# A hybrid transformer block: attention, state-space mixing, cross-attention and gated feed-forward

A Trainium2 kernel in Tile, and a series of changes to it. Each change is traced through the code, then its result is given.

The kernel runs one block over 1024 tokens of width 1024, phase by phase, each phase opening pools on an `ExitStack` and closing most of them at its end. Most matrix products split each fp32 operand into a `hi` and a `lo` part and sum three products in PSUM, and many of the large ones combine quarter matrices in a seven-product Winograd scheme. ScalarE and Pool write the `hi` parts, mostly the Vector engine writes the `lo` parts, and SP issues the DMAs, with intermediates such as `gu_d` and `x3_d` kept in DRAM. In the last phase `q5`, three `group` calls and two single-pass loops accumulate the down projection into `yac`, which is then normalised, scaled by `gpost` and added to rows of `x3_d`. The framework derives semaphore waits from the recorded tile accesses, and a slot is freed only after all accessors of its tile.

## The inputs

The reference program's inputs, by name, type and shape:

~~~text
x: float32 [1, 1024, 1024]
mem: float32 [1, 256, 1024]
g_pre_mix: float32 [1, 1024]
w_in: float32 [1, 1024, 10272]
conv_w: float32 [1, 4, 3072]
conv_b: float32 [1, 3072]
dt_bias: float32 [1, 32]
a_log: float32 [1, 32]
d_skip: float32 [1, 32]
g_ssm_norm: float32 [1, 2048]
w_br_att: float32 [1, 1024, 1024]
w_br_ssm: float32 [1, 2048, 1024]
w_mix_out: float32 [1, 1024, 1024]
g_post_mix: float32 [1, 1024]
g_pre_xa: float32 [1, 1024]
g_mem: float32 [1, 1024]
w_xq: float32 [1, 1024, 1024]
w_xkv: float32 [1, 1024, 2048]
w_xo: float32 [1, 1024, 1024]
g_post_xa: float32 [1, 1024]
g_pre_ffn: float32 [1, 1024]
w_gu: float32 [1, 1024, 5632]
w_down: float32 [1, 2816, 1024]
g_post_ffn: float32 [1, 1024]
~~~

## The kernel

This version passes the check below. Parts that the changes do not touch are left out, as marked.

~~~python
from contextlib import ExitStack
import concourse.bass as bass
import concourse.tile as tile
from concourse import mybir
from concourse.masks import make_identity
from concourse._compat import with_exitstack
F32 = mybir.dt.float32
F32R = mybir.dt.float32r
BF16 = mybir.dt.bfloat16
AF = mybir.ActivationFunctionType
ALU = mybir.AluOpType
PSUM = bass.MemoryType.PSUM
DRAM = bass.MemoryType.DRAM
P = 128
S = 1024
D = 1024
KT = D // P
NCH = S // P
HALF = 512
EPS = 1e-6
C_Q, C_K, C_V, C_Z = 0, 1024, 2048, 3072
C_X, C_DT, C_GA = 5120, 8192, 8224
NH, HD = 16, 64
NG, GH = 4, 8
FFN = 2816
NF = FFN // P
ML = 256
@with_exitstack
def hybrid_block(ctx, tc, a, out, dbg=None):
    nc = tc.nc
    V, A, G, T = nc.vector, nc.scalar, nc.gpsimd, nc.tensor
    def pool(stack, name, bufs=1, space=None, side=None):
        kw = {} if space is None else {"space": space}
        if side is not None:
            kw["side"] = side
        if space is not DRAM:
            kw["reuse_waits"] = "tile"
        return stack.enter_context(tc.tile_pool(name=name, bufs=bufs, **kw))
    uid = [0]
    def mk(pl, shape, dt, tag, bufs=None):
        uid[0] += 1
        kw = {} if bufs is None else {"bufs": bufs}
        return pl.tile(shape, dt, tag=tag, name=f"{tag}_{uid[0]}", **kw)
    dram = pool(ctx, "scratch", 1, DRAM)
    def scr(name, shape, dt=F32):
        return dram.tile(shape, dt, tag=name, name=name)
# ... lines 47 to 65 left out
    def hi_sb(o, i, eng=None):
        if eng is None:
            turn[0] += 1
            eng = "pa"[turn[0] % 2]
        if eng == "p":
            G.tensor_scalar(o, i, 1.0, 0.0, ALU.mult, ALU.add)
        elif eng == "v":
            V.tensor_copy(o, i)
        else:
            A.activation(o, i, AF.Copy)
    def lo_of(o, i, hi, eng=V):
        eng.tensor_tensor(o, i, hi.bitcast(F32), ALU.subtract)
    def mm3(ps, sh, sl, mh, ml, start, stop):
        first = T.matmul(ps, sh, mh, start=start, stop=False)
        T.matmul(ps, sh, ml, start=False, stop=False)
        T.matmul(ps, sl, mh, start=False, stop=stop)
        return first
    def load_split(wp, src, shape, rb=3, eng=None):
        raw = mk(wp, shape, F32, "wraw", bufs=rb)
        nc.sync.dma_start(raw, src)
        hi = mk(wp, shape, F32R, "whi")
        lo = mk(wp, shape, F32R, "wlo")
        hi_sb(hi, raw, eng)
        lo_of(lo, raw, hi)
        return hi, lo
    def colblock(w, c0, n=P):
        return w[:, c0:c0 + n].rearrange("(k p) f -> p k f", p=P)
# ... lines 93 to 109 left out
    with tc.tile_pool(name="ps_prm", bufs=2, space=PSUM) as pp:
# ... lines 111 to 115 left out
    def pcol(nm, k):
        c = P + rows[nm] + k
        return prmT[:, c:c + 1]
    def cw(t, f):
        return prmT[:, t * 24 + f:t * 24 + f + 1]
# ... lines 121 to 125 left out
    def rstd_of(ms):
        r = mk(stats, [P, 1], F32, "rstd")
        G.tensor_scalar(r, ms, EPS, None, ALU.add)
        G.tensor_tensor(r, r, mhalf, ALU.pow)
        return r
    def pre_norm(psp, xt, yt, gbc, outs):
        ms = mk(stats, [P, 1], F32, "ms")
        A.activation(yt, xt, AF.Square, scale=D ** -0.5, accum_out=ms)
        V.scalar_tensor_tensor(yt, xt, rstd_of(ms), gbc, ALU.mult, ALU.mult)
        for kh, (hi, lo) in enumerate(outs):
# ... lines 136 to 139 left out
            V.tensor_tensor(lo, pt, hi.bitcast(F32), ALU.subtract)
    def load_gain(pl, nm):
        t = mk(pl, [P, D], F32, nm)
        nc.sync.dma_start(t, a[nm][0].partition_broadcast(P))
        return t
    def winograd_weights(rawp, sfp, swp, loads, pool_ops=0):
        r0 = mk(rawp, [P, 4, 2, P], F32, "wr")
        r1 = mk(rawp, [P, 4, 2, P], F32, "wr")
        for r, kh in ((r0, 0), (r1, 1)):
            for dst, s in loads(r, kh):
                nc.sync.dma_start(dst, s)
        a11, a21, a12, a22 = r0[:, :, 0], r0[:, :, 1], r1[:, :, 0], r1[:, :, 1]
        s1, s2, s3, s4 = [mk(sfp, [P, 4, P], F32, "sf") for _ in range(4)]
        G.tensor_tensor(s1, a21, a22, ALU.add)
        G.tensor_tensor(s2, s1, a11, ALU.subtract)
        G.tensor_tensor(s3, a11, a21, ALU.subtract)
        G.tensor_tensor(s4, a12, s2, ALU.subtract)
        ws = []
        both = {}
        for i in ((6, 0, 1, 2, 3, 4, 5) if pool_ops else range(7)):
            both[i] = mk(swp, [P, 2, 4, P], F32R, "sw")
        for i, t in enumerate((a11, s1, s2, a12, s3, s4, a22)):
            w = both[i][:, 0], both[i][:, 1]
            on_pool = i < pool_ops
            hi_sb(w[0], t, "p" if on_pool else "a")
            lo_of(w[1], t, w[0], G if on_pool else V)
            ws.append(w)
        return ws
    def issue_behind(ins, mark):
        tc.add_manual_dep(ins.ins, mark.ins.name,
                          mybir.DependencyInfo(mybir.DependencyClass.NoSync, mybir.DependencyReason.DATA), reason="order")
    def acc3(ps, w, b, first, last):
        for k in range(4):
            T.matmul(ps, w[0][:, k, :], b[0][:, k, :], start=first and k == 0, stop=False, skip_group_check=True)
            T.matmul(ps, w[0][:, k, :], b[1][:, k, :], start=False, stop=False, skip_group_check=True)
            T.matmul(ps, w[1][:, k, :], b[0][:, k, :], start=False, stop=last and k == 3, skip_group_check=True)
    def winograd_pair(psp, ws, hb, y):
        wa11, ws1, ws2, wa12, ws3, ws4, wa22 = ws
        pa_, pc_ = mk(psp, [P, HALF], F32, "mm"), mk(psp, [P, HALF], F32, "mm")
        acc3(pa_, wa11, hb["b11"], True, False)
        A.activation(y[0][0], pa_, AF.Copy)
        acc3(pc_, ws1, hb["t1"], True, False)
        A.activation(y[1][1], pc_, AF.Copy)
        acc3(pa_, ws2, hb["t2"], False, False)
        A.activation(y[0][1], pa_, AF.Copy)
        pb_ = mk(psp, [P, HALF], F32, "mm")
        acc3(pb_, wa12, hb["b21"], True, True)
        V.tensor_tensor(y[0][0], y[0][0], pb_, ALU.add)
        acc3(pa_, ws3, hb["t3"], False, False)
        V.tensor_tensor(y[1][1], y[1][1], pa_, ALU.add)
        acc3(pc_, ws4, hb["b22"], False, True)
        V.tensor_tensor(y[0][1], y[0][1], pc_, ALU.add)
        acc3(pa_, wa22, hb["t4"], False, True)
        return pa_
    HB = ("b11", "b21", "b22", "t1")
    HT = ("t2", "t3", "t4")
    LATE_GATES = 4
    with ExitStack() as pa:
# ... lines 198 to 204 left out
        def block(r0, c0):
            ts = []
            for j in range(2):
                t = mk(rp, [P, 2, HALF], F32, "zr")
                nc.sync.dma_start(t, w_in[r0 + j * 256:r0 + (j + 1) * 256, c0:c0 + HALF].rearrange("(k p) f -> p k f", p=P))
                ts.append(t)
            return ts
        def blocks(c0):
            return block(0, c0), block(0, c0 + HALF), block(512, c0 + HALF), block(512, c0)
# ... lines 214 to 222 left out
            def load_x(c):
                xts[c] = mk(t4, [P, D], F32, "x4")
                nc.sync.dma_start(xts[c], x_in[c * P:(c + 1) * P, :])
# ... lines 226 to 232 left out
            def normed(c, eng):
                xt = xts[c]
                junk = mk(mt4, [P, D], BF16, "junk")
                ms = mk(stats, [P, 1], F32, "ms")
                A.activation(junk, xt, AF.Square, scale=D ** -0.5, accum_out=ms)
                eng.scalar_tensor_tensor(xt, xt, rstd_of(ms), gx, ALU.mult, ALU.mult)
                return xt
            def turned(yt, kh):
                pt = mk(psp, [P, 4, P], F32, "tr", bufs=6)
                for k in range(4):
                    T.transpose(pt[:, k, :], yt[:, (kh * 4 + k) * P:(kh * 4 + k + 1) * P], ident)
                return pt
# ... lines 245 to 248 left out
                def put(nm, t, eng=V):
                    hi, lo = (x[:, :, cs] for x in hb[nm])
                    A.activation(hi, t, AF.Copy)
                    eng.tensor_tensor(lo, t, hi.bitcast(F32), ALU.subtract)
                    return hi, lo
# ... lines 254 to 286 left out
        with ExitStack() as p1:
# ... lines 288 to 292 left out
            def put_z(c, i, x):
                if c % 2 == 0:
                    two["t"] = mk(op, [P, S], F32, "zo")
                sg = two["t"][:, c % 2 * HALF:(c % 2 + 1) * HALF]
                A.activation(sg, x, AF.Sigmoid)
                V.tensor_tensor(sg, x, sg, ALU.mult)
                nc.sync.dma_start(zs_d[c * P:(c + 1) * P, i * HALF:(i + 1) * HALF], sg)
            def put_v(c, i, x):
                vt = mk(op, [P, 8, P], F32R, "zo")
                xv = x.rearrange("p (h d) -> p h d", d=HD)
                A.activation(vt[:, :, 0:HD], xv, AF.Copy)
                V.tensor_tensor(vt[:, :, HD:P], xv, vt[:, :, 0:HD].bitcast(F32), ALU.subtract)
                nc.sync.dma_start(v_d[i][c * P:(c + 1) * P, :], vt.rearrange("p h d -> p (h d)").bitcast(F32))
            def token_major(j, c0, put, i0):
                a11, a21, a22, a12 = raw0 if j == 0 else blocks(c0)
                banks = ["ma", "mb"][::1 if j % 2 == 0 else -1]
                def both(fn):
                    for q in range(2):
                        fn(q)
                def product(ps, ts, nm, first, last):
                    bh, bl = hb[nm]
                    ws = []
# ... lines 315 to 327 left out
                def bank(x):
                    return [mk(psp, [P, HALF], F32, banks[x]) for _ in range(4)]
# ... lines 330 to 332 left out
                E_ = V if j == 0 else G
# ... lines 334 to 356 left out
                for c in range(4):
                    w.append(mk(kp, [P, HALF], F32, "zk"))
                    V.tensor_tensor(w[c], u[c], pb_[c], ALU.add)
                product(pb_, s4, "b22", False, True)
                for c in range(4):
                    V.tensor_tensor(w[c], w[c], pa_[c], ALU.add)
# ... lines 363 to 376 left out
        dtp = pool(ph, "dtp", side="right")
        dtm = mk(dtp, [P, NCH, 32], F32, "dtm")
        acm = mk(dtp, [P, NCH, 32], F32, "acm")
        nacm = mk(dtp, [P, NCH, 32], F32, "nacm")
        eam = mk(dtp, [P, NCH, 32], F32, "eam")
        wm = mk(dtp, [P, NCH, 32], F32, "wm")
        cdm = mk(dtp, [P, NCH, 32], F32, "cdm")
        with ExitStack() as p1:
            rp = pool(p1, "xraw", 3, side="right")
# ... lines 386 to 391 left out
            def adjacent(c0):
                def loads(r, kh):
                    yield r.rearrange("p k b f -> p k (b f)"), w_in[kh * 512:(kh + 1) * 512, c0:c0 + 2 * P].rearrange("(k p) f -> p k f", p=P)
                return loads
            pend = []
            def tail(f, acc):
                dst = xs_d[f // 4][:, (f % 4) * P:(f % 4 + 1) * P] if f < 16 else bt_d[f - 16]
                for half in range(2):
                    pt = mk(ps1, [P, HALF], F32, "tr")
# ... lines 401 to 407 left out
            def conv(f, y):
# ... lines 409 to 416 left out
                if f >= 20:
                    nc.sync.dma_start(cf_d[f - 20], acc)
                else:
                    pend.append((f, acc))
            def gate(f, y):
                A.activation(y, y, AF.Sigmoid)
                nc.sync.dma_start(g_d[f * P:(f + 1) * P, :], y)
# ... lines 424 to 434 left out
            gts = [(C_GA + f * P, f, gate) for f in range(0, 16 - LATE_GATES, 2)]
            order = [(-(-(i + 0.5) / len(l)), n, j) for n, l in enumerate((jobs, gts)) for i, j in enumerate(l)]
            order = [t[2] for t in sorted(order, key=lambda t: t[:2])]
            order.remove(gts[-1])
            order.append(gts[-1])
            def dt_chain():
                aneg = mk(cp, [P, 1], F32, "aneg")
# ... lines 442 to 444 left out
                QT = S // 4
# ... lines 446 to 486 left out
                A.activation(cdm, cdm, AF.Exp)
            for i, j in enumerate(order):
                if i == 6:
                    dt_chain()
                pair(*j, 3 if i == 0 else 0)
            while pend:
                tail(*pend.pop(0))
            b12 = tuple(mk(hp_, [P, 4, HALF], F32R, "t1" + s) for s in "hl")
            for i in range(2):
                nc.sync.dma_start(b12[i].bitcast(F32), hb_d[i])
            quarters = [[hb["b11"], b12], [hb["b21"], hb["b22"]]]
            def hT(k, half):
                return tuple(t[:, k % 4, :] for t in quarters[k // 4][half])
        pa2.close()
        with ExitStack() as p2:
# ... lines 502 to 517 left out
            PIN = 8
            FQ = 1
            def dense(c0, evac):
                st = {}
                def first():
                    st["w"] = load_split(wp, colblock(w_in, c0), [P, KT, P], 1)
                def part(half, kk):
# ... lines 525 to 534 left out
                    return run
                return [first] + [part(half, kk) for half in range(2) for kk in range(KT // FQ)]
            heads = {}
            def qk_proj(hp):
# ... lines 539 to 564 left out
            def gate_proj(gi):
                def ev(ps, half):
                    gt = mk(t2, [P, HALF], F32, "gt")
                    A.activation(gt, ps, AF.Sigmoid)
                    nc.sync.dma_start(g_d[gi * P:(gi + 1) * P, half * HALF:(half + 1) * HALF], gt)
                return dense(C_GA + gi * P, ev)
            def scores(h, half, tb, betas):
                def run():
                    hd = heads[h]
                    b = half * 4 + tb
                    L = (b + 1) * P
                    beta = mk(bp, [P, (half + 1) * HALF], F32, f"beta{half}")
                    nb = mk(nbp, [P, S], F32, "nb")
                    betas.append(beta)
                    for s0 in range(0, L, HALF):
                        s1 = min(L, s0 + HALF)
                        ps = mk(psc, [P, HALF], F32, "sc")[:, :s1 - s0]
                        T.matmul(ps, hd["q"][:, b * P:(b + 1) * P], hd["kh"][:, s0:s1], start=True, stop=False)
                        marks.append(T.matmul(ps, hd["q"][:, b * P:(b + 1) * P], hd["kl"][:, s0:s1], start=False, stop=True))
                        A.activation(nb[:, s0:s1], ps, AF.Sigmoid, scale=-(HD ** -0.5))
                        A.activation(beta[:, s0:s1], ps, AF.Sigmoid, scale=HD ** -0.5)
# ... lines 586 to 590 left out
            LAG = 3
            def values(h, half, betas):
                st = {}
                ni = 4 * (half + 1)
                def tr(i):
                    if i == 0:
                        if half == 0:
                            vt = mk(vp, [P, NCH, P], F32R, "v")
                            nc.sync.dma_start(vt.bitcast(F32), v_d[h // 8][:, (h % 8) * P:(h % 8 + 1) * P].rearrange("(c p) d -> p c d", p=P))
                            heads[h]["v"] = vt
# ... lines 601 to 609 left out
                def av(i):
# ... lines 611 to 614 left out
                    T.matmul(po[:, off:], vt[:, i, :], wh[:, off:], start=i == 0, stop=False)
                    marks.append(T.matmul(po[:, off:], vt[:, i, :], wl[:, off:], start=False, stop=i == ni - 1))
                    if i == ni - 1:
                        hp, j = h // 2, h % 2
# ... lines 619 to 626 left out
                def step(i):
                    def run():
                        if i < ni:
                            tr(i)
                        if i >= LAG:
                            av(i - LAG)
                    return run
                return [step(i) for i in range(ni + LAG)]
            def interleave(*lists):
                items = []
                for n, (l, a0, a1) in enumerate(lists):
                    for i, f in enumerate(l):
                        items.append((a0 + (a1 - a0) * (i + 0.5) / len(l), n, f))
                for _, _, f in sorted(items, key=lambda t: t[:2]):
                    f()
            def qk_quanta(hp):
                if hp >= NH // 2:
                    return [[]] * 4
                q, k = qk_proj(hp)
                n = KT // FQ + 1
                return [q[:n], q[n:] + k[:1], k[1:n], k[n:]]
# ... lines 648 to 650 left out
            NM = 2 * NH
# ... lines 652 to 655 left out
            for m in range(NM):
                h, half = m // 2, m % 2
                hp, r = m // 4, m % 4
                s1 = [scores((m + 1) // 2, (m + 1) % 2, tb, betas[m + 1]) for tb in range(4)] if m + 1 < NM else []
                if r == 3:
                    nxt = qk_quanta(hp + 2)
# ... lines 662 to 669 left out
    with ExitStack() as p3:
# ... lines 671 to 677 left out
        def bc(t, c, g, n=HD):
            return t[:, c, g * GH:(g + 1) * GH].unsqueeze(2).to_broadcast([P, GH, n])
        def v3(t, n=HD):
            return t.rearrange("p (h d) -> p h d", d=n)
        grp = {}
        chk = {}
        def open_group(g):
            d = grp[g] = {}
            d["gng"] = mk(gb, [P, HALF], F32, "gng")
            nc.sync.dma_start(d["gng"], a["g_ssm_norm"][0][g * HALF:(g + 1) * HALF].partition_broadcast(P))
        def prep(n):
            g, c = divmod(n, NCH)
            if c == 0:
                open_group(g)
# ... lines 692 to 701 left out
            pm = mk(ps, [P, P], F32, "pm")
            marks.append(T.matmul(pm, bfm, cfm, start=True, stop=True))
            cb = mk(sm, [P, P], F32, "cb")
            A.activation(cb, pm, AF.Copy)
# ... lines 706 to 711 left out
            if c > 0:
# ... lines 713 to 715 left out
                lo_of(cl, cfm, ch)
            if c < NCH - 1:
                btm = mk(sm, [P, P], F32, "btm")
                nc.sync.dma_start(btm, bt_d[g][rows_, :])
# ... lines 720 to 729 left out
        def states(n):
            g, c = divmod(n, NCH)
            d, gd = chk[n], grp[g]
            if c == NCH - 1:
                return
            pst_ = mk(ps, [P, HALF], F32, "pst")
            marks.append(mm3(pst_, d["bh"], d["bl"], d["xwh"], d["xwl"], True, True))
            state = mk(gb, [P, HALF], F32, "state")
            if c == 0:
                A.activation(state, pst_, AF.Copy)
            else:
                G.tensor_tensor(v3(state), v3(gd["state"]), bc(cdm, c, g), ALU.mult)
                V.tensor_tensor(state, state, pst_, ALU.add)
# ... lines 743 to 748 left out
        def outp(n):
            g, c = divmod(n, NCH)
            d, gd = chk[n], grp[g]
            rows_ = slice(c * P, (c + 1) * P)
# ... lines 753 to 763 left out
            pd = mk(ps, [P, 2 * HALF], F32, "pd")
            marks.append(T.matmul(pd[:, HALF:HALF + 96], seg[:, GH - 1, :], xc[:, HALF - 96:], start=True, stop=True))
            for h in range(GH - 1):
                T.matmul(pd[:, h * HD:h * HD + 96], seg[:, h, :], xc[:, h * HD:h * HD + 96], start=True, stop=True)
            V.tensor_tensor(y[:, HALF - HD:], xs[:, HALF - HD:], pd[:, HALF + 32:HALF + 96], ALU.add)
            V.tensor_tensor(y[:, :HALF - HD], xs[:, :HALF - HD], pd[:, :HALF - HD], ALU.add)
            G.tensor_tensor(y, y, zs, ALU.mult)
            junk = mk(t2, [P, HALF], BF16, "junk", bufs=2)
            ms = mk(stats, [P, 1], F32, "ms")
            A.activation(junk, y, AF.Square, scale=float(HALF) ** -0.5, accum_out=ms)
            V.scalar_tensor_tensor(y, y, rstd_of(ms), gd["gng"], ALU.mult, ALU.mult)
        def flip(n):
            g, c = divmod(n, NCH)
            half, ci = divmod(c, 4)
            gd = grp[g]
# ... lines 779 to 790 left out
        def branch(g, half, f):
# ... lines 792 to 801 left out
            if g == 0:
                A.activation(acc[f][:, sl], pb, AF.Copy)
            else:
                V.tensor_tensor(acc[f][:, sl], acc[f][:, sl], pb, ALU.add)
        mh = mk(ot, [P, KT, ML], F32R, "oth")
# ... lines 807 to 810 left out
        def memory(m):
            xt = mk(wp, [P, D], F32, "wraw", bufs=3)
            nc.sync.dma_start(xt, a["mem"][0][m * P:(m + 1) * P, :])
            junk = mk(wp, [P, D], F32, "wlo")
            ms = mk(stats, [P, 1], F32, "ms")
            A.activation(junk, xt, AF.Square, scale=D ** -0.5, accum_out=ms)
            V.scalar_tensor_tensor(xt, xt, rstd_of(ms), gm, ALU.mult, ALU.mult)
            for kh in range(2):
                pt = mk(ps, [P, 4, P], F32, "mm", bufs=2)
                for k in range(4):
                    T.transpose(pt[:, k, :], xt[:, (kh * 4 + k) * P:(kh * 4 + k + 1) * P], ident)
                ks, cs = slice(kh * 4, kh * 4 + 4), slice(m * P, (m + 1) * P)
                A.activation(mh[:, ks, cs], pt, AF.Copy)
                V.tensor_tensor(mlo[:, ks, cs], pt, mh[:, ks, cs].bitcast(F32), ALU.subtract)
        def mem_quanta():
            st = {}
            def kload(f):
                def run():
                    st["w", f] = load_split(wp, colblock(a["w_xkv"][0], f * P), [P, KT, P], 3, "a")
                return run
# ... lines 831 to 844 left out
            def vload(n, kk):
                def run():
                    src = a["w_xkv"][0][kk * 256:(kk + 1) * 256, D + n * HALF:D + (n + 1) * HALF].rearrange("(k p) f -> p k f", p=P)
                    st["v", n, kk] = load_split(wp, src, [P, 2, HALF], 3, "a")
                return run
# ... lines 850 to 868 left out
            yield loads[1]
            for i, ps_ in enumerate(parts):
                if i + 2 < len(loads):
                    yield loads[i + 2]
# ... lines 873 to 876 left out
        NQ = len(mq)
        def mem_work(upto):
            while mq and NQ - len(mq) < upto:
                mq.pop(0)()
        MEM_SPAN = 11
        NN = NG * NCH
        todo = []
        for n in range(-3, NN + 4):
# ... lines 885 to 897 left out
            if 0 <= n - 2 < NN:
                flip(n - 2)
                if (n - 2) % 4 == 3:
                    g, c = divmod(n - 2, NCH)
                    todo += [(n + 2, lambda g=g, hf_=c // 4, f=f: branch(g, hf_, f)) for f in range(KT)]
        for t in todo:
            t[1]()
    ph.close()
    def big_weight(wb, w, npool=0):
        wh, wl = [], []
        for k in range(KT):
            raw = mk(wb, [P, D], F32, "wraw", bufs=2)
            nc.sync.dma_start(raw, w[k * P:(k + 1) * P, :])
            both = mk(wb, [P, 2, D], F32R, f"bw{k}", bufs=1)
            wh.append(both[:, 0, :])
            wl.append(both[:, 1, :])
            hi_sb(wh[k], raw, "p" if k < npool else None)
            lo_of(wl[k], raw, wh[k], G if k < npool else V)
        return wh, wl
    x1 = ExitStack()
    wbig = pool(x1, "wbigA", 8, side="right")
    with ExitStack() as p4:
# ... lines 920 to 924 left out
        for k in range(KT):
            oh.append(mk(op, [P, S], F32R, f"oh{k}"))
            ol.append(mk(op, [P, S], F32R, f"ol{k}"))
            for half in range(2):
                sl = slice(half * HALF, (half + 1) * HALF)
# ... lines 930 to 948 left out
    AFTER_M, AFTER_O = 5, 5
    marks = []
    def out_proj(half, act, w, t4, psp, x_src, x_dst, gpost, gpre, nxt):
        wh, wl = w
        for ci in range(4):
            c = half * 4 + ci
            cs = slice(ci * P, (ci + 1) * P)
            xt = mk(t4, [P, D], F32, "x4")
            nc.sync.dma_start(xt, x_src[c * P:(c + 1) * P, :])
            pb = mk(psp, [P, D], F32, "p2")
            for k in range(KT):
                ah, al = act[k // 4]
                for n in range(2):
                    ns = slice(n * HALF, (n + 1) * HALF)
                    mm3(pb[:, ns], ah[:, k % 4, cs], al[:, k % 4, cs], wh[k][:, ns], wl[k][:, ns], k == 0, k == KT - 1)
            yt = mk(t4, [P, D], F32, "x4")
            ms = mk(stats, [P, 1], F32, "ms")
            order = [A.activation(yt, pb, AF.Square, scale=D ** -0.5, accum_out=ms)]
            rs = rstd_of(ms)
            V.scalar_tensor_tensor(yt, pb, rs, gpost, ALU.mult, ALU.mult)
            order.append(V.tensor_tensor(xt, xt, yt, ALU.add))
            order.append(nc.sync.dma_start(x_dst[c * P:(c + 1) * P, :], xt))
            marks.append(order)
            pre_norm(psp, xt, yt, gpre, [(hi[:, :, cs], lo[:, :, cs]) for hi, lo in nxt])
    px = ExitStack()
    h2 = pool(px, "h2", 8)
    wq = pool(px, "wq", 2)
    xt4 = ExitStack()
    t4 = pool(xt4, "t4x", 3)
    psx = ExitStack()
    psp = pool(psx, "psx", 2, PSUM)
    def quad(pl, tag):
        return [tuple(mk(pl, [P, 4, HALF], F32R, tag) for _ in range(2)) for _ in range(2)]
    def wq_load(rawp, tag, src, rb=None, eng=None):
        raw = mk(rawp, [P, KT, P], F32, tag, rb)
        nc.sync.dma_start(raw, src)
        hi = mk(wq, [P, KT, P], F32R, "qhi")
        lo = mk(wq, [P, KT, P], F32R, "qlo")
        hi_sb(hi, raw, eng)
        lo_of(lo, raw, hi)
        return hi, lo
    def behind(marks):
        st = ExitStack()
        for m in marks:
            st.enter_context(tc.issue_after(m.ins))
        return st
    def proj(w, act):
        pq = mk(psp, [P, HALF], F32, "mm")
        for k in range(KT):
            hi, lo = act[k // 4]
            mm3(pq, w[0][:, k, :], w[1][:, k, :], hi[:, k % 4, :], lo[:, k % 4, :], k == 0, k == KT - 1)
        return pq
    with ExitStack() as q1:
        gpool = pool(q1, "gx")
        gpost, gpre = load_gain(gpool, "g_post_mix"), load_gain(gpool, "g_pre_xa")
        mg = []
        for half in range(2):
            sl = slice(half * HALF, (half + 1) * HALF)
            mg.append(quad(h2, "h2"))
            for k in range(KT):
                hi, lo = mg[half][k // 4]
                hi_sb(hi[:, k % 4, :], acc[k][:, sl], "a")
                lo_of(lo[:, k % 4, :], acc[k][:, sl], hi[:, k % 4, :])
        hx = [quad(accp, "a8")]
        out_proj(0, mg[0], wmix, t4, psp, x_in, x2_d, gpost, gpre, hx[0])
        hx.append(quad(h2, "h2"))
        out_proj(1, mg[1], wmix, t4, psp, x_in, x2_d, gpost, gpre, hx[1])
        with behind(marks[AFTER_M]):
            wqs = [wq_load(wbig, "wraw", colblock(a["w_xq"][0], f * P), 2, "a") for f in range(2)]
    pre = [proj(wqs[f], hx[0]) for f in range(2)]
    x1.close()
    with ExitStack() as q2:
# ... lines 1021 to 1030 left out
        for f in range(KT):
            w = wqs[f] if f < 2 else wq_load(t4, "x4", colblock(a["w_xq"][0], f * P))
            for half in range(2):
                if f < 2 and half == 0:
# ... lines 1035 to 1037 left out
        for m in range(2):
            t = mk(t4, [P, D], F32, "x4")
            nc.sync.dma_start(t, vx_d[m * P:(m + 1) * P, :])
            vh.append(mk(wq, [P, D], F32R, "qhi"))
            vl.append(mk(wq, [P, D], F32R, "qlo"))
            hi_sb(vh[m], t)
            lo_of(vl[m], t, vh[m])
# ... lines 1045 to 1083 left out
        turn_(0, 0)
        for i, (half, h) in enumerate(steps):
            if half == 0:
                soft(4 + h)
# ... lines 1088 to 1090 left out
    with ExitStack() as q3:
        gpool = pool(q3, "gx3")
        wbig = pool(q3, "wbigB", 8, side="right")
        wxo = big_weight(wbig, a["w_xo"][0], 2)
        gpost, gpre = load_gain(gpool, "g_post_xa"), load_gain(gpool, "g_pre_ffn")
        hf = [quad(accp, "a8")]
        out_proj(0, ox[0], wxo, t4, psp, x2_d, x3_d, gpost, gpre, hf[0])
        hf.append(quad(h2, "h2"))
        out_proj(1, ox[1], wxo, t4, psp, x2_d, x3_d, gpost, gpre, hf[1])
        with behind(marks[NCH + AFTER_O]):
            wgu = [wq_load(wbig, "wraw", colblock(a["w_gu"][0], c0), 2, "a") for c0 in (0, FFN)]
        pre = [proj(w, hf[0]) for w in wgu]
    xt4.close()
    psx.close()
    w_gu, w_dn = a["w_gu"][0], a["w_down"][0]
    NSTD = 2
    q6 = ExitStack()
    fdp = pool(q6, "fd0", 1, side="right")
    rp = pool(q6, "rawf", 3, side="right")
    with ExitStack() as q4:
# ... lines 1111 to 1115 left out
        def gated(f, half, gate, up):
            sg = mk(t2, [P, HALF], F32, "t2")
            A.activation(sg, gate, AF.Sigmoid)
            V.tensor_tensor(sg, sg, gate, ALU.mult)
            V.tensor_tensor(sg, sg, up, ALU.mult)
            nc.sync.dma_start(gu_d[f * P:(f + 1) * P, half * HALF:(half + 1) * HALF], sg)
        def standard(f):
            ws = wgu if f == 0 else [wq_load(rp, "wr", colblock(w_gu, c0 + f * P)) for c0 in (0, FFN)]
            for half in range(2):
                gate, up = pre if f == half == 0 else [proj(w, hf[half]) for w in ws]
                gated(f, half, gate, up)
        b11, b21 = hf[0]
        b12, b22 = hf[1]
        t1, t2_, t3 = [tuple(mk(pl, [P, 4, HALF], F32R, tag) for _ in range(2))
                       for pl, tag in ((h2, "h2"), (h2, "h2"), (tx, "tx"))]
        def whole(pair, k, eng):
            t = mk(t2, [P, HALF], F32, "t2")
            eng.tensor_tensor(t, pair[0][:, k, :].bitcast(F32), pair[1][:, k, :].bitcast(F32), ALU.add)
            return t
        def split(t, pair, k):
            hi_sb(pair[0][:, k, :], t, "a")
            lo_of(pair[1][:, k, :], t, pair[0][:, k, :])
        def combos(k):
            x11, x12, x22 = whole(b11, k, G), whole(b12, k, V), whole(b22, k, G)
            V.tensor_tensor(x11, x12, x11, ALU.subtract)
            split(x11, t1, k)
            G.tensor_tensor(x12, x22, x12, ALU.subtract)
            split(x12, t3, k)
            V.tensor_tensor(x22, x22, x11, ALU.subtract)
            split(x22, t2_, k)
        for f in range(NSTD):
            standard(f)
            if f == 0:
                for k in range(4):
                    combos(k)
        t4n = tuple(mk(h2, [P, 4, HALF], F32R, "h2") for _ in range(2))
        for k in range(4):
            x21, x = whole(b21, k, G), whole(t2_, k, V)
            V.tensor_tensor(x21, x21, x, ALU.subtract)
            split(x21, t4n, k)
        hw = dict(b11=b11, b21=b21, b22=b22, t1=t1, t2=t2_, t3=t3, t4=t4n)
        def strassen(f):
            def loads(r, kh):
                for b in range(2):
                    yield r[:, :, b], w_gu[kh * 512:(kh + 1) * 512, b * FFN + f * P:b * FFN + (f + 1) * P].rearrange("(k p) f -> p k f", p=P)
            y = [[mk(t2, [P, HALF], F32, "t2"), mk(t2, [P, HALF], F32, "t2")], [None, mk(t2, [P, HALF], F32, "t2")]]
            p = winograd_pair(psp, winograd_weights(rp, sfp, swp, loads), hw, y)
            gated(f, 0, y[0][0], p)
            gated(f, 1, y[0][1], y[1][1])
        for f in range(NSTD, NF):
            strassen(f)
    px.close()
    with q6, ExitStack() as q5:
        NB, NO, NS = 4, 6, 5
        rw = pool(q5, "rawd", NB)
        op = pool(q5, "opd", NO)
        sfp = pool(q5, "sfd", NS)
        gpool = pool(q5, "gf")
        psp = pool(q5, "psd", 4, PSUM)
        gpost = load_gain(gpool, "g_post_ffn")
        yac_ = [mk(accp, [P, 2, D], F32, "a8") for _ in range(4)]
        yac = [yac_[c // 2][:, c % 2, :] for c in range(NCH)]
        bank = [0]
        def banks():
            bank[0] ^= 1
            return [mk(psp, [P, HALF], F32, "dn" + "ab"[bank[0]]) for _ in range(4)]
        def rows(t, f, n=1):
            return t[f * P:(f + n) * P, :].rearrange("(j p) s -> p j s", p=P)
        def whole_rows(f, raws):
            r = []
            for raw in raws:
                o = mk(op, [P, 4, HALF], F32R, "op").rearrange("p a t -> p (a t)")
                hi, lo = o[:, 0:S], o[:, S:2 * S]
                hi_sb(hi, raw, "a")
                lo_of(lo, raw, hi)
                r.append((hi, lo))
            return r
        o0 = []
        for nm, src in (("fg", gu_d), ("fw", w_dn)):
            raw = mk(rp, [P, S], F32, "wr")
            nc.sync.dma_start(raw, src[0:P, :])
            o = mk(fdp, [P, 2, S], F32R, nm)
            hi_sb(o[:, 0], raw, "a")
            lo_of(o[:, 1], raw, o[:, 0])
            o0.append((o[:, 0], o[:, 1]))
        for c in range(NCH):
            cs = slice(c * P, (c + 1) * P)
            if c % 4 == 0:
                b2 = [banks(), banks()]
            for n in range(2):
                ns = slice(n * HALF, (n + 1) * HALF)
                pd = b2[n][c % 4]
                mm3(pd, o0[0][0][:, cs], o0[0][1][:, cs], o0[1][0][:, ns], o0[1][1][:, ns], True, True)
                A.activation(yac[c][:, ns], pd, AF.Copy)
        def group(fs, first):
            raws = []
            for f in fs:
                raws.append((mk(rw, [P, 2, S], F32, "gr"), mk(rw, [P, 2, D], F32, "dr")))
                for r, src in zip(raws[-1], (gu_d, w_dn)):
                    if first:
                        nc.sync.dma_start(r[:, 0, 0:HALF], src[f * P:(f + 1) * P, 0:HALF])
                    else:
                        nc.sync.dma_start(r, rows(src, f, 2))
            if first:
                for f, rs in zip(fs, raws):
                    for r, src in zip(rs, (gu_d, w_dn)):
                        nc.sync.dma_start(r[:, 0, HALF:], src[f * P:(f + 1) * P, HALF:])
                        nc.sync.dma_start(r[:, 1, :], src[(f + 1) * P:(f + 2) * P, :])
            lo_, hi_ = slice(0, HALF), slice(HALF, S)
            quarter = {}
            for i, (g, d) in enumerate(raws):
                quarter[i] = dict(a11=g[:, 0, lo_], a21=g[:, 0, hi_], a12=g[:, 1, lo_], a22=g[:, 1, hi_],
                                  b11=d[:, 0, lo_], b12=d[:, 0, hi_], b21=d[:, 1, lo_], b22=d[:, 1, hi_])
            def tmp():
                return mk(sfp, [P, 2, HALF], F32, "sf")
            def operands(i, nm):
                q = quarter[i]
                o = mk(op, [P, 2, 2, HALF], F32R, "op")
                if nm == "1":
                    src = q["a11"], q["b11"]
                elif nm == "5":
                    t = q["5"] = tmp()
                    G.tensor_tensor(t[:, 0], q["a21"], q["a22"], ALU.add)
                    G.tensor_tensor(t[:, 1], q["b12"], q["b11"], ALU.subtract)
                    src = t
                elif nm == "6":
                    t = q["6"] = tmp()
                    G.tensor_tensor(t[:, 0], q["5"][:, 0], q["a11"], ALU.subtract)
                    G.tensor_tensor(t[:, 1], q["b22"], q["5"][:, 1], ALU.subtract)
                    src = t
                elif nm == "3":
                    t = q["3"] = tmp()
                    G.tensor_tensor(t[:, 0], q["a12"], q["6"][:, 0], ALU.subtract)
                    G.tensor_tensor(t[:, 1], q["b21"], q["6"][:, 1], ALU.subtract)
                    src = t[:, 0], q["b22"]
                elif nm == "7":
                    t = tmp()
                    G.tensor_tensor(t[:, 0], q["a11"], q["a21"], ALU.subtract)
                    G.tensor_tensor(t[:, 1], q["b22"], q["b12"], ALU.subtract)
                    src = t
                elif nm == "2":
                    src = q["a12"], q["b21"]
                elif nm == "4":
                    src = q["a22"], q["3"][:, 1]
                if isinstance(src, tuple):
                    for j in range(2):
                        hi_sb(o[:, 0, j], src[j], "a")
                        lo_of(o[:, 1, j], src[j], o[:, 0, j])
                else:
                    hi_sb(o[:, 0], src, "a")
                    lo_of(o[:, 1], src, o[:, 0])
                return o
            def product(ps, nm, start, stop, into):
                ops = [operands(i, nm) for i in range(len(fs))]
                n = len(fs)
                ci = [(c, i) for c in range(4) for i in range(n)]
                if nm == "1":
                    ci.sort(key=lambda t: t[1])
                for c, i in ci:
                    o, cs = ops[i], slice(c * P, (c + 1) * P)
                    st, sp = start and i == 0, stop and i == n - 1
                    T.matmul(ps[c], o[:, 0, 0, cs], o[:, 0, 1], start=st, stop=False, skip_group_check=True)
                    T.matmul(ps[c], o[:, 0, 0, cs], o[:, 1, 1], start=False, stop=False, skip_group_check=True)
                    T.matmul(ps[c], o[:, 1, 0, cs], o[:, 0, 1], start=False, stop=sp, skip_group_check=True)
                    if i == n - 1:
                        for r, j in into:
                            y = yac[4 * r + c][:, j * HALF:(j + 1) * HALF]
                            V.tensor_tensor(y, y, ps[c], ALU.add)
            pa_ = banks()
            product(pa_, "1", True, False, [(0, 0)])
            pc_ = banks()
            product(pc_, "5", True, False, [(1, 1)])
            product(pa_, "6", False, False, [(0, 1)])
            product(pc_, "3", False, True, [(0, 1)])
            product(pa_, "7", False, False, [(1, 1)])
            pb_ = banks_of(bank[0])
            product(pb_, "2", True, True, [(0, 0)])
            product(pa_, "4", False, True, [(1, 0)])
        def banks_of(b):
            return [mk(psp, [P, HALF], F32, "dn" + "ab"[b]) for _ in range(4)]
        for g0 in range(1, 19, 6):
            group([g0, g0 + 2, g0 + 4], g0 == 1)
        fs = [19, 20, 21]
        r2 = mk(rw, [P, 2, S], F32, "gr"), mk(rw, [P, 2, D], F32, "dr")
        for r, src in zip(r2, (gu_d, w_dn)):
            nc.sync.dma_start(r, rows(src, 19, 2))
        r1 = mk(rw, [P, 2, S], F32, "gr"), mk(rw, [P, 2, D], F32, "dr")
        for r, src in zip(r1, (gu_d, w_dn)):
            nc.sync.dma_start(r[:, 0, :], src[21 * P:22 * P, :])
        ops = [whole_rows(f, rs) for f, rs in zip(fs, ([r[:, 0] for r in r2], [r[:, 1] for r in r2], [r[:, 0] for r in r1]))]
        for c in range(NCH):
            cs = slice(c * P, (c + 1) * P)
            if c % 4 == 0:
                b2 = [banks(), banks()]
            if c % 2 == 0:
                xt2 = mk(rw, [P, 2, D], F32, ["gr", "dr"][c // 2 % 2])
                nc.sync.dma_start(xt2, rows(x3_d, c, 2))
            xt = xt2[:, c % 2]
            mss = []
            for n in range(2):
                ns = slice(n * HALF, (n + 1) * HALF)
                pd = b2[n][c % 4]
                for i, (gt, wd) in enumerate(ops):
                    mm3(pd, gt[0][:, cs], gt[1][:, cs], wd[0][:, ns], wd[1][:, ns], i == 0, i == len(fs) - 1)
                V.tensor_tensor(yac[c][:, ns], yac[c][:, ns], pd, ALU.add)
                if n == 0:
                    junk = mk(sfp, [P, 2, HALF], F32, "sf").rearrange("p j t -> p (j t)")
                mss.append(mk(stats, [P, 1], F32, "ms"))
                A.activation(junk[:, ns], yac[c][:, ns], AF.Square, scale=D ** -0.5, accum_out=mss[n])
            G.tensor_tensor(mss[0], mss[0], mss[1], ALU.add)
            r = rstd_of(mss[0])
            for n in range(2):
                ns = slice(n * HALF, (n + 1) * HALF)
                V.scalar_tensor_tensor(junk[:, ns], yac[c][:, ns], r, gpost[:, ns], ALU.mult, ALU.mult)
                V.tensor_tensor(xt[:, ns], xt[:, ns], junk[:, ns], ALU.add)
                nc.sync.dma_start(out[0][c * P:(c + 1) * P, ns], xt[:, ns])
    if dbg is not None:
        loc = dict(xs_d=xs_d, zs_d=zs_d, bf_d=bf_d, cf_d=cf_d, bt_d=bt_d, g_d=g_d, o_d=o_d, acs_d=acs_d, x2_d=x2_d, x3_d=x3_d)
        for nm, t in loc.items():
            if nm in dbg:
                nc.sync.dma_start(dbg[nm], t)
_INS = ["x", "mem", "g_pre_mix", "w_in", "conv_w", "conv_b", "dt_bias", "a_log", "d_skip", "g_ssm_norm",
        "w_br_att", "w_br_ssm", "w_mix_out", "g_post_mix", "g_pre_xa", "g_mem", "w_xq", "w_xkv", "w_xo",
        "g_post_xa", "g_pre_ffn", "w_gu", "w_down", "g_post_ffn"]
def kernel(**inputs):
    import numpy as _np
    import concourse.bacc as _bacc
    import concourse.tile as _tile
    from concourse import mybir as _mybir
    from concourse.bass_utils import run_bass_kernel_spmd as _run
    nc = _bacc.Bacc("TRN2", target_bir_lowering=False, num_devices=1)
    arrays, args = {}, {}
    for name in _INS:
        v = _np.ascontiguousarray(inputs[name])
        arrays[f"in_{name}_dram"] = v
        args[name] = nc.dram_tensor(f"in_{name}_dram", v.shape, _mybir.dt.from_np(v.dtype), kind="ExternalInput").ap()
    out = nc.dram_tensor("out_0_dram", (1, S, D), F32, kind="ExternalOutput").ap()
    with _tile.TileContext(nc, schedule_with_timeline_sim=True) as tc:
        hybrid_block(tc, args, out)
    r = _run(nc, [arrays], core_ids=[0])
    return r.results[0]["out_0_dram"]
~~~

## The check

Each version is built for the chip and then run in the instruction-level simulator with its race detector on. The run must end, and the outputs must be finite and agree with the reference within bounds. A version can fail by a data race (a PSUM bank conflict among them), a semaphore race, a deadlock, NaN or inf, wrong values, a read of memory that it has not written, or a refusal by the build. The simulator fills memory that was never written with NaN and refuses most reads of bytes that still belong to an earlier tile. Tile gives a tile its slot at its first write; tiles of one tag take their slots in the order in which the code first writes them, while other ready work may be reordered; a deadlock over slots is found when the kernel is built.

## Change 1, to the kernel above

~~~diff
--- before.py
+++ after.py
@@ -1172,7 +1172,6 @@
         sfp = pool(q5, "sfd", NS)
         gpool = pool(q5, "gf")
         psp = pool(q5, "psd", 4, PSUM)
-        gpost = load_gain(gpool, "g_post_ffn")
         yac_ = [mk(accp, [P, 2, D], F32, "a8") for _ in range(4)]
         yac = [yac_[c // 2][:, c % 2, :] for c in range(NCH)]
         bank = [0]
@@ -1226,6 +1225,7 @@
             for i, (g, d) in enumerate(raws):
                 quarter[i] = dict(a11=g[:, 0, lo_], a21=g[:, 0, hi_], a12=g[:, 1, lo_], a22=g[:, 1, hi_],
                                   b11=d[:, 0, lo_], b12=d[:, 0, hi_], b21=d[:, 1, lo_], b22=d[:, 1, hi_])
+            E_ = V if first else G
             def tmp():
                 return mk(sfp, [P, 2, HALF], F32, "sf")
             def operands(i, nm):
@@ -1236,12 +1236,12 @@
                 elif nm == "5":
                     t = q["5"] = tmp()
                     G.tensor_tensor(t[:, 0], q["a21"], q["a22"], ALU.add)
-                    G.tensor_tensor(t[:, 1], q["b12"], q["b11"], ALU.subtract)
+                    E_.tensor_tensor(t[:, 1], q["b12"], q["b11"], ALU.subtract)
                     src = t
                 elif nm == "6":
                     t = q["6"] = tmp()
                     G.tensor_tensor(t[:, 0], q["5"][:, 0], q["a11"], ALU.subtract)
-                    G.tensor_tensor(t[:, 1], q["b22"], q["5"][:, 1], ALU.subtract)
+                    E_.tensor_tensor(t[:, 1], q["b22"], q["5"][:, 1], ALU.subtract)
                     src = t
                 elif nm == "3":
                     t = q["3"] = tmp()
@@ -1295,6 +1295,7 @@
             return [mk(psp, [P, HALF], F32, "dn" + "ab"[b]) for _ in range(4)]
         for g0 in range(1, 19, 6):
             group([g0, g0 + 2, g0 + 4], g0 == 1)
+        gpost = load_gain(gpool, "g_post_ffn")
         fs = [19, 20, 21]
         r2 = mk(rw, [P, 2, S], F32, "gr"), mk(rw, [P, 2, D], F32, "dr")
         for r, src in zip(r2, (gu_d, w_dn)):
@@ -1327,7 +1328,7 @@
             for n in range(2):
                 ns = slice(n * HALF, (n + 1) * HALF)
                 V.scalar_tensor_tensor(junk[:, ns], yac[c][:, ns], r, gpost[:, ns], ALU.mult, ALU.mult)
-                V.tensor_tensor(xt[:, ns], xt[:, ns], junk[:, ns], ALU.add)
+                (G if c < 5 else V).tensor_tensor(xt[:, ns], xt[:, ns], junk[:, ns], ALU.add)
                 nc.sync.dma_start(out[0][c * P:(c + 1) * P, ns], xt[:, ns])
     if dbg is not None:
         loc = dict(xs_d=xs_d, zs_d=zs_d, bf_d=bf_d, cf_d=cf_d, bt_d=bt_d, g_d=g_d, o_d=o_d, acs_d=acs_d, x2_d=x2_d, x3_d=x3_d)
~~~

The `g_post_ffn` load moves below the `group` calls, half of the first group's "5" and "6" sums goes to the Vector engine, and the `xt` add goes to Pool for `c < 5`. Two things are to be checked: whether every reader of `t` waits for both engines' halves, and whether `gpost` is loaded into a live tile before the last loop's `scalar_tensor_tensor` reads it.

In the first group `E_` is `V`, so in "5" and "6" Pool writes `t[:, 0]` and the Vector engine writes `t[:, 1]`, which are disjoint bytes. `hi_sb(o[:, 0], src, "a")` and `lo_of(o[:, 1], src, o[:, 0])` read both halves; "6" reads the two halves of `q["5"]`, and "3" reads those of `q["6"]` on Pool. Each access is recorded against its tile, so each reader waits for the writer of every half it takes. Twelve `sf` tiles per group pass through `NS = 5` slots in an unchanged order, and a slot is freed only after all its accessors on either engine.

`load_gain` now follows the three `group` calls, none of which names `gpost`. Its tile is the only one in `gf`, which belongs to `q5` and stays open through the last loop. The name is bound before that loop, and `V.scalar_tensor_tensor` waits for the load's DMA. For `c` from 0 to 4 Pool adds `junk` to `xt`, both in SBUF, behind the Vector write, and the `out` DMA waits for that add.

Verdict: it passes the check.

Result: the version passed the check.

## Change 2, to the kernel above

This one passes the check and is taken as given; a later change starts from it.

~~~diff
--- before.py
+++ after.py
@@ -1162,8 +1162,15 @@
             p = winograd_pair(psp, winograd_weights(rp, sfp, swp, loads), hw, y)
             gated(f, 0, y[0][0], p)
             gated(f, 1, y[0][1], y[1][1])
+        ahead = []
         for f in range(NSTD, NF):
             strassen(f)
+            if f == 10:
+                for i, tag in enumerate(("qhi", "qlo", "qhi")):
+                    t = mk(wq, [P, 2, HALF], F32, tag)
+                    for j, src in enumerate((gu_d, w_dn)):
+                        nc.sync.dma_start(t[:, j], src[(1 + 2 * i) * P:(2 + 2 * i) * P, 0:HALF])
+                    ahead.append(t)
     px.close()
     with q6, ExitStack() as q5:
         NB, NO, NS = 4, 6, 5
~~~

## Change 3, on top of change 1

~~~diff
--- before.py
+++ after.py
@@ -1241,7 +1241,7 @@
                 elif nm == "6":
                     t = q["6"] = tmp()
                     G.tensor_tensor(t[:, 0], q["5"][:, 0], q["a11"], ALU.subtract)
-                    E_.tensor_tensor(t[:, 1], q["b22"], q["5"][:, 1], ALU.subtract)
+                    G.tensor_tensor(t[:, 1], q["b22"], q["5"][:, 1], ALU.subtract)
                     src = t
                 elif nm == "3":
                     t = q["3"] = tmp()
@@ -1328,7 +1328,7 @@
             for n in range(2):
                 ns = slice(n * HALF, (n + 1) * HALF)
                 V.scalar_tensor_tensor(junk[:, ns], yac[c][:, ns], r, gpost[:, ns], ALU.mult, ALU.mult)
-                (G if c < 5 else V).tensor_tensor(xt[:, ns], xt[:, ns], junk[:, ns], ALU.add)
+                (G if c < NCH - 1 else V).tensor_tensor(xt[:, ns], xt[:, ns], junk[:, ns], ALU.add)
                 nc.sync.dma_start(out[0][c * P:(c + 1) * P, ns], xt[:, ns])
     if dbg is not None:
         loc = dict(xs_d=xs_d, zs_d=zs_d, bf_d=bf_d, cf_d=cf_d, bt_d=bt_d, g_d=g_d, o_d=o_d, acs_d=acs_d, x2_d=x2_d, x3_d=x3_d)
~~~

The second half of the "6" sum returns to Pool in every group, and the final `xt` add runs on Pool for all row blocks but the last. Two things are to be checked: whether Pool's "6" subtraction waits for the Vector engine's write of `q["5"][:, 1]`, and whether each `out` DMA and each reuse of `junk`'s `sf` slot waits for the Pool add.

In the first group, `g0 == 1`, `E_` is `V` and writes `q["5"][:, 1]` for each of three row pairs. Pool's "6" line reads that half together with `q["b22"]`. The read is recorded against the same tile as the Vector write, so Pool gets a wait on the Vector engine's completion; `t[:, 0]` of "6" needs, of "5", only the half that Pool wrote itself. In the groups at 7 and 13 Pool writes both halves itself and the same recorded dependence orders them. The `sf` slot of "5" is freed after `hi_sb`, `lo_of` and both "6" reads.

For `c` from 0 to 6 Pool does 14 `xt` adds, and the Vector engine does the two of `c = 7`. Each add writes `xt[:, ns]`, and the `out` DMA reads just those bytes, so it waits for the engine that wrote them. `junk` takes one of 5 `sf` slots per row block; its release counts two ScalarE writes, two Vector writes and two adds. Pool's `rstd_of` for a block is written ahead of that block's adds, and a wait for a slot in this loop reaches only accesses written earlier in the code, so no wait turns back on itself.

Verdict: it passes the check.

Result: the version passed the check.

## Change 4, on top of change 1

~~~diff
--- before.py
+++ after.py
@@ -1236,7 +1236,7 @@
                 elif nm == "5":
                     t = q["5"] = tmp()
                     G.tensor_tensor(t[:, 0], q["a21"], q["a22"], ALU.add)
-                    E_.tensor_tensor(t[:, 1], q["b12"], q["b11"], ALU.subtract)
+                    G.tensor_tensor(t[:, 1], q["b12"], q["b11"], ALU.subtract)
                     src = t
                 elif nm == "6":
                     t = q["6"] = tmp()
~~~

The second half of the "5" sum returns to Pool in every group, while the first group's "6" half stays on the Vector engine. Two things are to be checked: whether the Vector engine's "6" subtraction waits for Pool's write of `q["5"][:, 1]`, and whether `hi_sb` and `lo_of` for "6" wait for both engines' halves of `t`.

"5" now has both halves written by `G.tensor_tensor`, one after the other, for three row pairs in the first group. In "6" Pool reads `q["5"][:, 0]` and, with `E_` equal to `V`, the Vector engine reads `q["5"][:, 1]`. That second read meets Pool's recorded write of the same bytes, so the Vector instruction carries a wait on Pool's completion. The tile of "5" keeps its `sf` slot until `hi_sb`, `lo_of` and both of these reads are done, so no later tile can overwrite it between.

For "6", `src` is the whole tile `t`: `hi_sb(o[:, 0], src, "a")` reads both halves on ScalarE and therefore waits for Pool's `t[:, 0]` and the Vector engine's `t[:, 1]`. `lo_of` reads the same two halves and also `o[:, 0]`, so it waits for ScalarE as well. "3" reads both halves of `q["6"]` on Pool under the same recorded dependences. The groups at 7 and 13 have `E_` equal to `G`, which puts both halves on Pool.

Verdict: it passes the check.

Result: the version passed the check.

## Change 5, to the kernel above

~~~diff
--- before.py
+++ after.py
@@ -1327,7 +1327,7 @@
             for n in range(2):
                 ns = slice(n * HALF, (n + 1) * HALF)
                 V.scalar_tensor_tensor(junk[:, ns], yac[c][:, ns], r, gpost[:, ns], ALU.mult, ALU.mult)
-                V.tensor_tensor(xt[:, ns], xt[:, ns], junk[:, ns], ALU.add)
+                (G if c < NCH - 1 else V).tensor_tensor(xt[:, ns], xt[:, ns], junk[:, ns], ALU.add)
                 nc.sync.dma_start(out[0][c * P:(c + 1) * P, ns], xt[:, ns])
     if dbg is not None:
         loc = dict(xs_d=xs_d, zs_d=zs_d, bf_d=bf_d, cf_d=cf_d, bt_d=bt_d, g_d=g_d, o_d=o_d, acs_d=acs_d, x2_d=x2_d, x3_d=x3_d)
~~~

The final add of `junk` into `xt` moves from the Vector engine to Pool for every row block but the last. Two things are to be checked: whether each `out` DMA waits for the Pool add that completes its half of `xt`, and whether `junk`'s `sf` slot is kept until Pool has read it.

For `c` from 0 to 6 the add reads and writes `xt[:, ns]` on Pool; `c = 7` stays on the Vector engine. The Trainium skill's page "GPSIMD Engine Reference" gives Pool no PSUM access, and both operands are in SBUF: `xt` is half of an `xt2` tile of `rawd`, `junk` a tile of `sfd`. The next line's DMA reads the same 512 columns, so it waits for Pool's completion. The add for `n = 1` writes the other 512 columns and does not touch what the first DMA reads.

`junk` is written in halves by `A.activation` and then by `V.scalar_tensor_tensor`, and Pool's add reads each half behind that Vector write. Its `sf` slot is released only after all six accessors of the row block, Pool's two included. Eight such tiles share `NS = 5` slots, so `c = 5` takes the first one released, which needs only the accesses of an earlier block. Those accesses wait for nothing from `c = 5`, and the waits for `junk` and `xt` in this loop point backwards in the code.

Verdict: it passes the check.

Result: the version passed the check.

## Change 6, on top of change 1

This one passes the check and is taken as given; a later change starts from it.

~~~diff
--- before.py
+++ after.py
@@ -1328,7 +1328,7 @@
             for n in range(2):
                 ns = slice(n * HALF, (n + 1) * HALF)
                 V.scalar_tensor_tensor(junk[:, ns], yac[c][:, ns], r, gpost[:, ns], ALU.mult, ALU.mult)
-                (G if c < 5 else V).tensor_tensor(xt[:, ns], xt[:, ns], junk[:, ns], ALU.add)
+                V.tensor_tensor(xt[:, ns], xt[:, ns], junk[:, ns], ALU.add)
                 nc.sync.dma_start(out[0][c * P:(c + 1) * P, ns], xt[:, ns])
     if dbg is not None:
         loc = dict(xs_d=xs_d, zs_d=zs_d, bf_d=bf_d, cf_d=cf_d, bt_d=bt_d, g_d=g_d, o_d=o_d, acs_d=acs_d, x2_d=x2_d, x3_d=x3_d)
~~~

## Change 7, on top of change 1

~~~diff
--- before.py
+++ after.py
@@ -1295,7 +1295,6 @@
             return [mk(psp, [P, HALF], F32, "dn" + "ab"[b]) for _ in range(4)]
         for g0 in range(1, 19, 6):
             group([g0, g0 + 2, g0 + 4], g0 == 1)
-        gpost = load_gain(gpool, "g_post_ffn")
         fs = [19, 20, 21]
         r2 = mk(rw, [P, 2, S], F32, "gr"), mk(rw, [P, 2, D], F32, "dr")
         for r, src in zip(r2, (gu_d, w_dn)):
~~~

The line that loads `g_post_ffn` into `gpost` after the `group` calls is removed. Two things are to be checked: whether the `gpost` read by the last loop's `scalar_tensor_tensor` names a tile that holds `g_post_ffn` in a pool still open, and whether pool `gf` can be left without a tile.

The removed line is the only one in `q5` that binds `gpost`. The last loop's `gpost[:, ns]` then names the tile bound in `q3` by `load_gain(gpool, "g_post_xa")`, in pool `gx3`, which closes with `q3`. It would also be the wrong gain, but that needs a finished build. `gf` has no tile, and nothing waits on it.

That old tile is released only after its last reader, at `c = 7`. The bytes of `gx3` pass to the pools that `q4` opens, and even with `kw["reuse_waits"] = "tile"` a tile over that old tile's bytes waits for that release. The read at `c = 7` needs every row of `gu_d`, which `gated` writes through `q4`'s tiles, so `standard(0)` cannot finish. Its `wgu` weights keep both `qhi` slots. `hi_sb` in `standard(1)` gets none, so its two raws keep two of the three `wr` slots. `strassen(2)` puts `r0` in the third, and the DMA into `r1` has no slot. `gu_d` is never completed, the last read never comes, and the circle is closed.

Verdict: it deadlocks.

Result: the version deadlocked.

~~~text
DeadlockException: Deadlock detected!
Tile wr_3746_18294 (needed by I-18297, InstDMACopy from kernel.py::150) is waiting for a slot of tag 'wr' of pool 'rawf' (bufs=3); all of that tag's slots are held by wr_3720_18138, wr_3723_18144, wr_3745_18293.
Tile qhi_3721_18140 (needed by I-18142, InstActivation from kernel.py::75) is waiting for a slot of tag 'qhi' of pool 'wq' (bufs=2); all of that tag's slots are held by qhi_3691_17927, qhi_3694_17933.
If the tiles on a line above must be live at the same time, raise bufs= for their tag or give some of them another tag.
  line 1353, in kernel: with _tile.TileContext(nc, schedule_with_timeline_sim=True) as tc:
~~~

## Change 8, on top of change 6

~~~diff
--- before.py
+++ after.py
@@ -1328,7 +1328,7 @@
             for n in range(2):
                 ns = slice(n * HALF, (n + 1) * HALF)
                 V.scalar_tensor_tensor(junk[:, ns], yac[c][:, ns], r, gpost[:, ns], ALU.mult, ALU.mult)
-                V.tensor_tensor(xt[:, ns], xt[:, ns], junk[:, ns], ALU.add)
+                (G if c < NCH - 1 else V).tensor_tensor(xt[:, ns], xt[:, ns], junk[:, ns], ALU.add)
                 nc.sync.dma_start(out[0][c * P:(c + 1) * P, ns], xt[:, ns])
     if dbg is not None:
         loc = dict(xs_d=xs_d, zs_d=zs_d, bf_d=bf_d, cf_d=cf_d, bt_d=bt_d, g_d=g_d, o_d=o_d, acs_d=acs_d, x2_d=x2_d, x3_d=x3_d)
~~~

The final add of `junk` into `xt` moves from the Vector engine to Pool for every row block but the last. Two things are to be checked: whether Pool's add waits for the Vector engine's write of `junk` and its slot outlasts that read, and whether each `out` DMA waits for the add on its half of `xt`.

`V.scalar_tensor_tensor` writes `junk[:, ns]`, and for `c` from 0 to 6 the reader is now `G.tensor_tensor`. Reader and writer touch the same bytes of one tile, so Pool carries a wait on the Vector engine's completion; `c = 7` keeps both on the Vector engine with a wait of its own. `junk` is the row block's only `sf` tile, one of `NS = 5` slots, and its release counts both halves' ScalarE, Vector and add accesses. When `c = 5` needs a slot, an earlier block's two Pool adds have to be done, and they depend on nothing of `c = 5`.

The add writes `xt[:, ns]` in place, and `nc.sync.dma_start(out[0][c * P:(c + 1) * P, ns], xt[:, ns])` reads those 512 columns, so it waits for Pool in 14 cases and for the Vector engine in two. The other half of `xt` is separate bytes. The `xt2` slot is freed after its four `out` DMAs. `gpost` is bound to a tile of the open pool `gf` ahead of the loop.

Verdict: it passes the check.

Result: the version passed the check.

## Change 9, on top of change 2

~~~diff
--- before.py
+++ after.py
@@ -1179,7 +1179,6 @@
         sfp = pool(q5, "sfd", NS)
         gpool = pool(q5, "gf")
         psp = pool(q5, "psd", 4, PSUM)
-        gpost = load_gain(gpool, "g_post_ffn")
         yac_ = [mk(accp, [P, 2, D], F32, "a8") for _ in range(4)]
         yac = [yac_[c // 2][:, c % 2, :] for c in range(NCH)]
         bank = [0]
@@ -1233,6 +1232,7 @@
             for i, (g, d) in enumerate(raws):
                 quarter[i] = dict(a11=g[:, 0, lo_], a21=g[:, 0, hi_], a12=g[:, 1, lo_], a22=g[:, 1, hi_],
                                   b11=d[:, 0, lo_], b12=d[:, 0, hi_], b21=d[:, 1, lo_], b22=d[:, 1, hi_])
+            E_ = V if first else G
             def tmp():
                 return mk(sfp, [P, 2, HALF], F32, "sf")
             def operands(i, nm):
@@ -1243,12 +1243,12 @@
                 elif nm == "5":
                     t = q["5"] = tmp()
                     G.tensor_tensor(t[:, 0], q["a21"], q["a22"], ALU.add)
-                    G.tensor_tensor(t[:, 1], q["b12"], q["b11"], ALU.subtract)
+                    E_.tensor_tensor(t[:, 1], q["b12"], q["b11"], ALU.subtract)
                     src = t
                 elif nm == "6":
                     t = q["6"] = tmp()
                     G.tensor_tensor(t[:, 0], q["5"][:, 0], q["a11"], ALU.subtract)
-                    G.tensor_tensor(t[:, 1], q["b22"], q["5"][:, 1], ALU.subtract)
+                    E_.tensor_tensor(t[:, 1], q["b22"], q["5"][:, 1], ALU.subtract)
                     src = t
                 elif nm == "3":
                     t = q["3"] = tmp()
@@ -1302,6 +1302,7 @@
             return [mk(psp, [P, HALF], F32, "dn" + "ab"[b]) for _ in range(4)]
         for g0 in range(1, 19, 6):
             group([g0, g0 + 2, g0 + 4], g0 == 1)
+        gpost = load_gain(gpool, "g_post_ffn")
         fs = [19, 20, 21]
         r2 = mk(rw, [P, 2, S], F32, "gr"), mk(rw, [P, 2, D], F32, "dr")
         for r, src in zip(r2, (gu_d, w_dn)):
@@ -1334,7 +1335,7 @@
             for n in range(2):
                 ns = slice(n * HALF, (n + 1) * HALF)
                 V.scalar_tensor_tensor(junk[:, ns], yac[c][:, ns], r, gpost[:, ns], ALU.mult, ALU.mult)
-                V.tensor_tensor(xt[:, ns], xt[:, ns], junk[:, ns], ALU.add)
+                (G if c < NCH - 1 else V).tensor_tensor(xt[:, ns], xt[:, ns], junk[:, ns], ALU.add)
                 nc.sync.dma_start(out[0][c * P:(c + 1) * P, ns], xt[:, ns])
     if dbg is not None:
         loc = dict(xs_d=xs_d, zs_d=zs_d, bf_d=bf_d, cf_d=cf_d, bt_d=bt_d, g_d=g_d, o_d=o_d, acs_d=acs_d, x2_d=x2_d, x3_d=x3_d)
~~~

The `g_post_ffn` load moves below the `group` calls, half of the first group's "5" and "6" sums goes to the Vector engine, and the `xt` adds of all row blocks but the last go to Pool. Two things are to be checked: whether `gpost` is loaded into a live tile before its first read, and whether readers of `t`, `junk` and `xt` wait for whichever engine wrote them.

`gpool` is pool `gf`, opened on `q5`, which closes after the last loop. `load_gain` makes its single tile and starts the DMA that fills it; the three `group` calls ahead of it never name `gpost`. The first reader is `V.scalar_tensor_tensor` at `c = 0`, which waits for that DMA. The `ahead` tiles of the version it starts from have only DMA writers, so `px.close()` leaves no late reader on their bytes.

In the group at `g0 == 1` Pool writes `t[:, 0]` and the Vector engine `t[:, 1]` for "5" and "6". `hi_sb` and `lo_of` take both halves and wait for both engines; "6" takes each half of `q["5"]`, and "3" takes both of `q["6"]`, each behind its recorded writer. In the last loop Pool adds `junk` for `c` from 0 to 6 behind the Vector write, and each of the 16 `out` DMAs waits for the add on its own half of `xt`. `junk` keeps its `sf` slot, one of 5, until both adds have read it.

Verdict: it passes the check.

Result: the version passed the check.
